# A change to a kernel

A Trainium2 kernel in raw Bass. Each change is traced through the code before it is run; then its result is given, and at the end why.

## The inputs

From the reference program:

~~~python
D_MODEL = 1024
BATCH = 1
SEQ = 512
DEPTH = 2
N_MIXERS = 2
EPS = 1e-6
ATTN_HEADS = 16
ATTN_KV_HEADS = 4
ATTN_HEAD_DIM = D_MODEL // ATTN_HEADS
ATTN_GROUP = ATTN_HEADS // ATTN_KV_HEADS
WINDOW = 128
BLOCK = 128
ROPE_THETA = 500000.0
ROPE_DIM = ATTN_HEAD_DIM // 4
Q_W = ATTN_HEADS * ATTN_HEAD_DIM
KV_W = ATTN_KV_HEADS * ATTN_HEAD_DIM
MEM_LEN = 256
MEM_HEADS = 4
MEM_HEAD_DIM = 128
MEM_W = MEM_HEADS * MEM_HEAD_DIM
LRU_WIDTH = D_MODEL
LRU_BLOCKS = 8
LRU_BLOCK_DIM = LRU_WIDTH // LRU_BLOCKS
LRU_C = 8.0
CONV_WIDTH = 4
CONV_LEFT = (CONV_WIDTH - 1) // 2
ATTN_IN_W = Q_W + 2 * KV_W + MEM_W
LRU_IN_W = 2 * LRU_WIDTH + MEM_W
MIX_OUT_W = Q_W + MEM_W
D_FF = 4 * D_MODEL
NEG = -1e30
GRID_W = 64
WIN_H_MAX = 8
WIN_W = 16
COL_BLOCK = 16
COL_SLAB = 32
NA_HEADS = 8
NA_HEAD_DIM = 64
NA_WIDTH = NA_HEADS * NA_HEAD_DIM
GLA_HEADS = 4
GLA_DK = 64
GLA_DV = 128
GLA_QK_WIDTH = GLA_HEADS * GLA_DK
GLA_V_WIDTH = GLA_HEADS * GLA_DV
GLA_GATE_RANK = 16
GLA_TAU = 16.0
def setup_inputs(seed=0):
    out = dict(first_inputs(seed))
    for name, value in second_inputs(seed + 1).items():
        if name != "x":
            out[name + "_2"] = value
    return out
def setup_inputs(seed=0):
    import zlib
    import numpy as np
    out = dict(_drawn_inputs(seed))
    spreads = {}
    factors = {'mem_norm': 7.019,
     'attn_sinks': 8.0,
     'lru_ba': 36.867,
     'lru_bx': 8.0,
     'ffn1_norm_2': 4.528,
     'na_rpb_2': 3.245,
     'na_gain_2': 16.299,
     'gla_gain_2': 27.004,
     'ffn2_norm_2': 6.389,
     'b_gate_f_2': 2.939,
     'b_gate_b_2': 2.746}
    for name, (base, spread) in spreads.items():
        noise = np.random.default_rng([zlib.crc32(name.encode()), seed]).standard_normal(out[name].shape)
        drawn = base * np.exp(spread * noise) if base else spread * noise
        out[name] = __import__('jax').numpy.asarray(drawn.astype(out[name].dtype))
    for name, factor in factors.items():
        out[name] = (out[name] * factor).astype(out[name].dtype)
    return out
~~~

## The kernel

This version passes the check below. Parts that the changes do not touch are left out, as marked.

~~~python
import itertools
import math
import numpy as np
import concourse.bass as bass
from concourse import mybir
F32 = mybir.dt.float32
F32R = mybir.dt.float32r
I32 = mybir.dt.int32
U8 = mybir.dt.uint8
ALU = mybir.AluOpType
ACT = mybir.ActivationFunctionType
AX_X = mybir.AxisListType.X
P = 128
D = 1024
DT = D // P
S = 512
SB = S // P
MEM = 256
DEPTH = 2
# ... lines 20 to 22 left out
WIN_HEADS, WIN_KV, WIN_GROUP, WIN_D = 16, 4, 4, 64
MEM_HEADS, MEM_D = 4, 128
CONV = 4
ROWS, COLS = 8, 64
CB = 16
SLAB_C = 32
NCB = COLS // CB
# ... lines 30 to 33 left out
SLAB_T = 16
BANK = 512
# ... lines 36 to 43 left out
NA_OFF = [int(np.clip(j * CB - 8, 0, COLS - SLAB_C)) - j * CB for j in range(NCB)]
# ... lines 45 to 49 left out
    def __init__(self, name, kind, slabs, tiles, blocks, layer=None, group=None, norm=None, next_norm=None, src=None,
                 alpha=None, last=False, tile0=0):
        self.name, self.kind, self.slabs, self.tiles, self.blocks = name, kind, slabs, tiles, blocks
        self.ktiles = tiles // blocks
        self.layer, self.group, self.src, self.alpha, self.tile0 = layer, group, src, alpha, tile0
        self.norm = norm
        self.next_norm = next_norm
        self.last = last
# ... lines 58 to 100 left out
for _p, _next in zip(PHASES, PHASES[1:] + [None]):
# ... lines 102 to 106 left out
BY_NAME = {_p.name: _p for _p in PHASES}
MEM_SLAB = BY_NAME["memk0"].at["slab"]
MEM_SLABS = 8
IN_TILES = (10, 8, 0, 2, 4, 6, 12, 14)
GATED_TILES = (12, 13, 14, 15, 8, 9, 10, 11, 16, 17, 18, 19, 0, 1, 4, 5, 20, 21, 22, 23, 2, 3, 6, 7)
# ... lines 112 to 121 stand in the diff
KEYS = 1
SUB = 64
CODES = 32
GLINK = 2
SPREAD = (4, 5, 2, 3)
# ... lines 127 to 136 left out
def program(nc, a, out):
    def sem(name):
        return nc.alloc_semaphore(name)
    base = 16512
    KB = 1024
# ... lines 142 to 148 left out
    w_hi = at("w_hi", [2, SLAB_T * P], F32R, o_spl)
    w_lo = at("w_lo", [2, SLAB_T * P], F32R, o_spl + 16 * KB)
    eps_ones = at("eps_ones", [P], F32, o_mem)
    mk = [at(f"mk{l}", [MEM_HEADS, MEM], F32, o_mem + 8 * l * KB) for l in range(DEPTH)]
    mv = [at(f"mv{l}", [MEM // P, MEM_HEADS * MEM_D], F32, o_mem + (8 * l + 4) * KB) for l in range(DEPTH)]
# ... lines 154 to 157 left out
    mem_hi = at("mem_hi", [DT, MEM], F32R, o_big + 48 * KB)
    mem_lo = at("mem_lo", [DT, MEM], F32R, o_big + 72 * KB)
# ... lines 160 to 201 left out
    nk = at("nk", [4, S], F32, o_big + 56 * KB)
# ... lines 203 to 221 left out
    ident = const("ident", [P])
# ... lines 223 to 231 left out
    tmp = const("tmp", [2, S])
# ... lines 233 to 240 left out
    rec = const("rec", [4])
# ... lines 242 to 257 left out
    ps = nc.alloc_psum_tensor("ps", [P, 8, BANK], F32)
# ... lines 259 to 267 left out
    lo_done = sem("lo_done")
    mm_done = sem("mm_done")
    evac = sem("evac")
    mv_mm = sem("mv_mm")
# ... lines 272 to 292 left out
    r_ready = sem("r_ready")
    silu_done = sem("silu_done")
    hval = sem("hval")
# ... lines 296 to 301 stand in the diff
    sm_ready = sem("sm_ready")
    exp_done = sem("exp_done")
    esink_done = sem("esink_done")
    pt_psum = sem("pt_psum")
# ... lines 306 to 313 stand in the diff
    ot_ready = sem("ot_ready")
    rope_step = sem("rope_step")
    rope_sc = sem("rope_sc")
# ... lines 317 to 319 left out
    rope_done = sem("rope_done")
# ... lines 321 to 401 left out
    Q = 4
    EV0 = 2 * Q
    def wait_all_dense(eng, slab):
        eng.wait_ge(evac, EV0 + Q * slab)
    class Unit:
        pass
    def window_units():
        us = []
        for pair, half, b in itertools.product(range(2), range(2), range(SB)):
            u = Unit()
            kbs = [k for k in (b - 1, b, b + 1) if 0 <= k < SB]
            u.nk, u.d, u.kind, u.wide, u.nh, u.s_bank = len(kbs), WIN_D, "window", True, 4, 0
            k0 = kbs[0] * P
            heads = [(g, 2 * half + i) for g in range(2) for i in range(2)]
            u.q = [proj[g * WIN_D:(g + 1) * WIN_D, pair * 4 + i, b * P:(b + 1) * P] for g, i in heads]
            u.k = [proj[g * WIN_D:(g + 1) * WIN_D, 8 + pair, k0:k0 + u.nk * P] for g, i in heads]
            u.mask = win_mask[:, (kbs[0] - b + 1) * P:(kbs[0] - b + 1 + u.nk) * P]\
                .unsqueeze(1).to_broadcast([P, 2, u.nk * P])
# ... lines 420 to 426 stand in the diff
            u.lo = mixA_lo[:, t0:t0 + 2, b * P:(b + 1) * P]
            us.append(u)
        return us
    def memory_units(l):
        us = []
        q0, nh = ((12, 4), (16, 2))[l]
        hi, lo, t0 = ((mixA_hi, mixA_lo, 8), (mixM_hi, mixM_lo, 0))[l]
        for b, h0 in itertools.product(range(SB), range(0, MEM_HEADS, nh)):
            u = Unit()
            u.nk, u.d, u.kind, u.layer, u.nh = MEM // P, MEM_D, "memory", l, nh
            u.q = [proj[:, q0 + h0 + i, b * P:(b + 1) * P] for i in range(nh)]
            u.k = [mk[l][:, h0 + i, :] for i in range(nh)]
# ... lines 439 to 448 left out
        us = []
# ... lines 450 to 473 left out
    SECTIONS = {"window": window_units() + memory_units(0), "mem1": memory_units(1),
                "near0": near_units(0), "near1": near_units(1)}
    un = fin = 0
    for name, us in SECTIONS.items():
# ... lines 478 to 482 left out
    def score_sb(u):
        if u.n < 2:
            return sc_first[u.n][:]
        rows = sc_n if u.kind == "near" else sc_m if u.kind == "memory" and u.layer else sc
        return rows[:, u.n % 2, :, 0:u.nk * P]
    def turned(u):
        if u.kind == "memory" and u.layer:
            return pt_m[:, u.n % 2].rearrange("p b h k -> p b (h k)")
        return (pt_n if u.kind == "near" else pt)[:, u.n % 2, 0:u.nk, :]
    def turned_ps(u):
        if u.nh == 2:
# ... lines 494 to 499 stand in the diff
        return ps[:, u.s_bank:u.s_bank + u.nh // 2, :].rearrange("p b (h k) -> p (b h) k", h=2)
    def score_pieces(u, i):
# ... lines 502 to 514 stand in the diff
        return o_all[:, u.j, :] if u.kind == "near" else tmp[:, u.f % 2, :]
    def out_sb(u):
        o = out_row(u)
        return o[:, u.half * 256:u.half * 256 + 256] if u.kind == "near" else o[:, 0:u.ntile * P]
    NVT = {}
    NVT["window"], NVT["gla0"], NVT["near0"], NVT["gla1"], NVT["near1"] = 0, 2, 2 + 2, 2 + 6, 2 + 8
    OUT2_AT = [BY_NAME[f"out2_{l}"].at["slab"] for l in range(DEPTH)]
    GATED_AT = [BY_NAME[f"in2_{l}"].at["slab"] for l in range(DEPTH)]
    def gated_tile(t):
        n = GATED_TILES[t]
        if n >= 20:
            return (nq, nk)[n % 4 // 2][:, 2 + n % 2, :]
        return (nq, nk, nv, gqk, gv)[n // 4][:, n % 4, :]
# ... lines 528 to 541 left out
    def _(sp):
# ... lines 543 to 549 left out
        sp.dma_start(ident[:], a["ident"]).then_inc(const_in, 16)
        sp.dma_start(na_mask[:], a["na_mask"]).then_inc(const_in, 16)
        for p in PHASES:
            w = p.tiles * P
            if p.name == "in1_1":
                sp.wait_ge(o_psum, SECTIONS["window"][-1].n + 1)
                sp.dma_start(wg_lru[:], a["gates"][:, 0:4].rearrange("p n w -> p n w")).then_inc(wg_in[0], 16)
                for j in range(p.slabs):
                    s = MIX_IN + j
                    sp.wait_ge(lo_done, s - 1)
# ... lines 560 to 564 left out
            with sp.Fori(1 if p.name == "in1_0" else 0, p.slabs // 2) as i:
                for q in range(2):
                    sp.wait_ge(lo_done, 2 * i + (p.at["slab"] + q - 1))
# ... lines 568 to 574 left out
    def _(pool):
        pool.memset(neg_half[:], -0.5).then_inc(half_set, 1)
        def rope_halves(n):
# ... lines 578 to 581 left out
            pool.wait_ge(evac, EV0 + Q * (n + 2))
            t0 = ROPE_TILES[2 * n]
            for lane in (0, WIN_D):
                for to, src in ((lane, lane + 8), (lane + 8, lane)):
# ... lines 586 to 591 stand in the diff
            return (DT - 1) * (n - 1) - 4 * (n > gained(MIX_NEXT))
        def squares(n, wait, own=DT):
            pool.wait_ge(ss_mm, n)
# ... lines 595 to 647 left out
        def exponents(l):
            pool.wait_ge(gs_done, l + 1)
            for s, H in enumerate(STEPS):
# ... lines 651 to 654 left out
                for part in range(2):
                    to = dec[:, decay_slot(s), part].rearrange("p f s -> p (f s)").rearrange("p (n u h) -> p n u h", u=2, h=H)
# ... lines 657 to 665 left out
        def near(l):
# ... lines 667 to 669 left out
            def bias(u):
                off = NA_OFF[u.j] + 16
# ... lines 672 to 683 left out
            pool.wait_ge(evac, EV0 + Q * (GATED_AT[l] + 4))
# ... lines 685 to 690 left out
                                            [:, :, c0:c0 + SLAB_C])
                last.then_inc(vg_ready, 1)
            for u in us[2:]:
# ... lines 694 to 699 stand in the diff
                squares(n, lambda m: pool.wait_ge(evac, 3 * m + half_out(0, 0)), 4)
                for b in range(4):
                    pool.wait_ge(half_sq, b + 1)
                    pool.wait_ge(ssq_ready, 4 + b + DT * n)
                    pool.tensor_tensor(ssq[:], ssq[:], tmp[:, b % 2, :], ALU.add).then_inc(ssq_ready, 1)
# ... lines 705 to 709 left out
            if p.kind == "resid" and p.last:
                e = Q // p.blocks
                n, wait = gained(p.next_norm), lambda m: pool.wait_ge(evac, e * m + (EV0 + Q * p.at["slab"] + e))
                if p.name in ("out2_0", "out2_1"):
                    wait = lambda m: pool.wait_ge(evac, m + (EV0 + Q * (p.at["slab"] + 2) + 1))
# ... lines 715 to 718 left out
    TERMS = ((0, 0), (0, 1), (1, 0))
    @blk.tensor
    def _(pe):
# ... lines 722 to 734 left out
        def memory_sums():
            pe.wait_ge(mem_sq_done, 1)
            pe.matmul(ps[:, 6, 0:MEM], ones[:], mem_sq[:, 0, :], start=True, stop=True).then_inc(mem_ss, 1)
# ... lines 738 to 751 left out
        def product(p, src, ready=None, base_ready=0, rms=None):
            s0 = p.at["slab"]
            def slab(i, q, between=None):
                pe.wait_ge(lo_done, 2 * i + (s0 + q + 1))
                if not (isinstance(i, int) and s0 + 2 * i + q < 2):
                    pe.wait_ge(evac, 2 * Q * i + (EV0 + Q * (s0 + q - 1)))
                order = [(b, k) for b in range(p.blocks) for k in range(p.ktiles)]
                for b, k in order:
# ... lines 760 to 763 left out
                    to = ps[:, 2 * q + b, :]
# ... lines 765 to 767 left out
                    if k == p.ktiles - 1:
                        last.then_inc(mm_done, Q // p.blocks)
# ... lines 770 to 788 left out
        def first_out(q, k0, k1):
            s = MEM_SLAB + MEM_SLABS + q
            if k0 == 0:
# ... lines 792 to 798 stand in the diff
                                     (mixA_hi, mixA_lo)[xp][:, k, :], start=(k == 0 and m == 0),
                                     stop=(k == 11 and m == 2))
            if k1 == 12:
                last.then_inc(mm_done, Q)
        def gated_out(l, m):
# ... lines 804 to 806 left out
            if b == 0:
                pe.wait_ge(lo_done, s + 1)
            if m < 2:
                pe.wait_ge(evac, EV0 + Q * OUT2_AT[l])
            else:
                pe.wait_ge(evac, EV0 + Q * OUT2_AT[l] + m - 1)
# ... lines 813 to 817 left out
            last.then_inc(mm_done, 1)
        def near_out(p):
            l, s0 = p.layer - 2, p.at["slab"] + 2
            by_row = dict(j=NCB, r=ROWS)
            pe.wait_ge(ot_ready, SECTIONS[f"near{l}"][-1].f + 1)
            for m in range(DT):
                q, b = m // 4, m % 4
                if b == 0:
                    pe.wait_ge(lo_done, s0 + q + 1)
                if m == 6:
                    pe.wait_ge(evac, EV0 + Q * s0)
                to = ps[:, m, :].rearrange("p (r j c) -> p r j c", j=NCB, c=CB)
                for k in range(4):
                    t = (b * 4 + k) * P
                    parts = (mixN_hi[:, k, :].rearrange("p (j r c) -> p r j c", **by_row),
                             mixN_lo[:, :, k, :].rearrange("p j (r c) -> p r j c", r=ROWS))
                    for n, (wp, xp) in enumerate(TERMS):
# ... lines 835 to 867 stand in the diff
                pe.wait_ge(s_read, u.n)
            if u.kind == "memory" and u.layer == 0:
# ... lines 870 to 887 stand in the diff
                for i in range(u.nh):
                    last = pe.transpose(turned_ps(u)[:, kb, i * P:(i + 1) * P],
                                        score_sb(u)[:, i, kb * P:(kb + 1) * P], ident[:])
            last.then_inc(pt_psum, 1)
        def weigh(u):
            pe.wait_ge(pt_ready, u.n + 1)
            if u.n:
                pe.wait_ge(o_ready, u.n)
            for i in range(u.nh):
                for kb in range(u.nk):
                    last = pe.matmul(ps[:, u.o_bank, u.o_col + i * u.d:u.o_col + (i + 1) * u.d],
# ... lines 899 to 914 stand in the diff
                                     turned(u)[:, kb, 2 * g * P:2 * (g + 1) * P], start=(kb == 0), stop=(kb == u.nk - 1))
            last.then_inc(o_psum, 1)
        def turn_out(u):
            if u.kind == "near":
                pe.wait_ge(on_ready, u.nf + 1)
            else:
                pe.wait_ge(o_ready, u.n + 1)
            if u.f:
                pe.wait_ge(ot_ready, u.f)
            for t in range(u.ntile):
                last = pe.transpose(ps[:, u.ot_bank, u.ot_col + t * P:u.ot_col + (t + 1) * P],
                                    out_row(u)[:, t * P:(t + 1) * P], ident[:])
            last.then_inc(ot_psum, 1)
        def attention(us):
# ... lines 929 to 934 stand in the diff
                    scores(us[n + 2])
                if n in OUT_FILL and n + 2 >= len(us):
# ... lines 937 to 944 stand in the diff
                    weigh(u)
                if n in OUT_FILL and n + 2 < len(us):
                    first_out(*OUT_FILL[n])
# ... lines 948 to 950 left out
            pe.wait_ge(ot_ready, us[-1].f + 1)
        def half_slab(s, b, bank, ready=None):
            for k in range(DT):
                if ready is not None:
# ... lines 955 to 960 left out
            last.then_inc(mm_done, Q // 2)
        def gated(p):
# ... lines 963 to 965 left out
            def block(t):
                s, b = s0 + 2 + t // 2, t % 2
                if b == 0:
                    pe.wait_ge(lo_done, s + 1)
                if t < 2:
                    pe.wait_ge(gy_done, 2 * l + 2)
                else:
                    pe.wait_ge(evac, EV0 + Q * (s - 1) + Q // 2 * (b + 1))
                half_slab(s, b, 6 + b)
            def levels(j):
                s = j - 1
                if j == 0:
                    pe.wait_ge(gprep, l + 1)
                    pe.wait_ge(evac, EV0 + Q * (s0 + 2))
# ... lines 980 to 1011 left out
            def turn_gated():
                pe.wait_ge(evac, EV0 + Q * (s0 + 6))
# ... lines 1014 to 1133 left out
        def first_projection(p):
# ... lines 1135 to 1144 left out
            for j in range(p.slabs):
# ... lines 1146 to 1149 left out
                bank = 2 * (j % 2)
                if j == p.slabs - 1:
                    bank = 6
# ... lines 1153 to 1264 left out
        def gate_products(l, norm):
# ... lines 1266 to 1268 left out
            for d in range(2):
                for f in range(2):
                    for b in range(SB):
                        row, col = slice(CODES * b, CODES * (b + 1)), (2 * d + f) * P
# ... lines 1273 to 1300 left out
    def _(act):
        def split_high(s, q, w, i=0, stride=0):
            act.wait_ge(slab_in[q], 16 * (s // 2 + 1) + 8 * stride * i)
            if not (isinstance(i, int) and s < 2):
                act.wait_ge(mm_done, Q * (s - 1) + Q * stride * i)
            act.activation(w_hi[:, q, 0:w], w_raw[:, q, 0:w], ACT.Copy).then_inc(hi_done, 1)
        def pick(t, j):
            return t[:, bass.ds(j, 1), :].rearrange("p a s -> p (a s)")
        def each_slab(p, epilogue, first=0, after=None):
            s0, n2 = p.at["slab"], p.slabs // 2
            w = max(p.tiles, p.next_tiles) * P
            def body(i, split):
                for q in range(2):
                    ahead = p.name == "out1_0" and isinstance(i, int) and i == q == 0
                    if ahead:
                        act.wait_ge(slab_in[0], 16 * (s0 // 2 + 2))
                        act.wait_ge(mm_done, Q * (s0 + 1))
                        for n, done in enumerate((out_hi, hi_done)):
                            h = slice(6 * P * n, 6 * P * (n + 1))
                            act.activation(w_hi[:, 0, h], w_raw[:, 0, h], ACT.Copy).then_inc(done, 1)
# ... lines 1321 to 1336 left out
        def epilogue(p):
            s0 = p.at["slab"]
            def relu2(i, q):
                for b in range(2):
                    j = 4 * i + (2 * q + b)
                    act.wait_ge(hval, j + (p.at["hid"] + 1))
                    act.activation(pick(hid_hi, j), tmp[:, b, :], ACT.Copy).then_inc(hid_h, 1)
            def swiglu(i, q):
                j = 2 * i + q
                act.wait_ge(evac, 2 * Q * i + (EV0 + Q * (s0 + q) + 2))
                act.activation(tmp[:, 0, :], tmp[:, 0, :], ACT.Silu).then_inc(silu_done, 1)
                act.wait_ge(hval, j + (p.at["hid"] + 1))
                act.activation(pick(hid_hi, j), tmp[:, 1, :], ACT.Copy).then_inc(hid_h, 1)
            def resid(i, q):
                if not p.last or p.next_norm == NORMS - 1:
                    return
                for b in range(p.blocks):
                    m = 2 * p.blocks * i + (p.blocks * q + b)
                    act.wait_ge(evac, 2 * Q * i + (EV0 + Q * (s0 + q) + Q // p.blocks * (b + 1)))
                    act.wait_ge(vec_in, 16)
                    g = vec[:, bass.ds(m + (VEC["norm"] + DT * p.next_norm), 1)]
                    act.activation(pick(xg_hi, m), pick(x, m), ACT.Copy, scale=g).then_inc(xg_h, 1)
# ... lines 1359 to 1370 left out
        def memory_high():
            for k in range(DT):
                act.wait_ge(mem_g, k + 1)
                act.activation(mem_hi[:, k, :], mem_raw[:, k, :], ACT.Copy).then_inc(mem_h, 1)
        def first_tables(slab):
# ... lines 1376 to 1380 left out
            if slab == 2:
# ... lines 1382 to 1385 left out
                act.activation(mem_rms, ps[:, 6, 0:MEM], ACT.Sqrt, bias=eps_c[:], scale=1.0 / D).then_inc(mem_rt, 1)
# ... lines 1387 to 1391 left out
        def exponentials(u, n):
            s_ = score_sb(u)
            act.wait_ge(nm_ready, u.n + 1)
            if n >= 2:
                act.wait_ge(rec_done, u.n - 1)
            for i in range(u.nh):
                last = act.activation(s_[:, i, :], s_[:, i, :], ACT.Exp, bias=nmx[:, u.n % 2, i:i + 1],
                                      accum_out=rowsum[:, u.n % 2, i:i + 1])
            last.then_inc(exp_done, 1)
            if u.kind == "window":
                act.wait_ge(sm_ready, u.n + 1)
                act.activation(esink[:, u.n % 2, :], smx[:, u.n % 2, :], ACT.Exp).then_inc(esink_done, 1)
        def take_turned(u, n):
            act.wait_ge(pt_psum, u.n + 1)
            if n >= 2:
# ... lines 1407 to 1434 stand in the diff
            for n, dst in enumerate(dsts):
                act.wait_ge(vt_psum, n0 + n + 1)
                act.activation(dst, ps[:, 4 + n % 2, :], ACT.Copy).then_inc(vt_ready, 1)
        def mixer():
            lam = lam_s
            def split(s):
                split_high(s, s % 2, SLAB_T * P)
# ... lines 1442 to 1486 left out
            def high(n):
                act.wait_ge(y_done, n + 1)
                act.activation(mixL_hi[:, n, :], l_y[:, n % 2, :], ACT.Copy).then_inc(y_hi, 1)
            def next_high(h, b):
                m = 4 * h + b
                act.wait_ge(evac, half_out(h, b))
                if h:
                    if b >= 2:
                        act.wait_ge(ssq_ready, DT * gained(MIX_NEXT) + 3 + b)
                    act.activation(tmp[:, b % 2, :], x[:, m, :], ACT.Square).then_inc(half_sq, 1)
                act.activation(xg_hi[:, m, :], x[:, m, :], ACT.Copy, scale=v("norm", DT * MIX_NEXT + m)).then_inc(xg_h, 1)
# ... lines 1498 to 1535 left out
        def gated(p):
# ... lines 1537 to 1570 left out
            def turned_gated(half):
                act.wait_ge(vt_psum, NVT[f"gla{l}"] + half + 1)
                bank = turn_bank(half)
# ... lines 1574 to 1583 left out
            def turned_values(j):
                act.wait_ge(vt_psum, NVT[f"near{l}"] + j + 1)
                bank = (2, 4)[j % 2]
# ... lines 1587 to 1692 left out
    def _(dve):
        def pick(t, j):
            return t[:, bass.ds(j, 1), :].rearrange("p a s -> p (a s)")
        def split_low(s, q, w, i=0, stride=0):
            dve.wait_ge(hi_done, (s + 1) + stride * i)
            dve.tensor_tensor(w_lo[:, q, 0:w], w_raw[:, q, 0:w], w_hi[:, q, 0:w].bitcast(F32), ALU.subtract)\
                .then_inc(lo_done, 1)
# ... lines 1700 to 1719 left out
        def epilogue(p):
# ... lines 1721 to 1725 left out
            def first_scaled(i, q):
                j, us = 2 * i + q, SECTIONS["window"]
                bank = 6 if j == p.slabs - 1 else 2 * q
# ... lines 1729 to 1736 left out
            def buffers_free(i, q):
                dve.wait_ge(lo_done, 2 * i + (s0 + q + 2))
            def relu2(i, q):
                buffers_free(i, q)
                for b in range(2):
                    block_done(i, q, b)
                    dve.tensor_tensor(tmp[:, b, :], ps[:, 2 * q + b, :], r_bc[:], ALU.mult).then_inc(evac, Q // 2)
# ... lines 1744 to 1752 left out
            def swiglu(i, q):
                j = 2 * i + q
                buffers_free(i, q)
                for b in range(2):
                    block_done(i, q, b)
                    dve.tensor_tensor(tmp[:, b, :], ps[:, 2 * q + b, :], r_bc[:], ALU.mult).then_inc(evac, Q // 2)
                read(i, q, 1)
                dve.wait_ge(silu_done, j + (p.at["swi"] + 1))
                dve.tensor_tensor(tmp[:, 1, :], tmp[:, 0, :], tmp[:, 1, :], ALU.mult).then_inc(hval, 1)
# ... lines 1762 to 1764 left out
            def resid(i, q):
                bank = 2 * q
                if p.name == "out1_0" and isinstance(i, int) and i == 0:
                    bank = 6 + q
# ... lines 1769 to 1773 left out
                if p.name == "out1_0" and isinstance(i, int) and i == q == 0:
# ... lines 1775 to 1778 left out
                    dve.tensor_tensor(w_lo[:, 0, 6 * P:12 * P], w_raw[:, 0, 6 * P:12 * P],
                                      w_hi[:, 0, 6 * P:12 * P].bitcast(F32), ALU.subtract).then_inc(lo_done, 1)
# ... lines 1781 to 1821 left out
        def first_tables(slab):
# ... lines 1823 to 1831 left out
            if slab == 3:
                memory_gains()
            if slab == 4:
# ... lines 1835 to 1851 stand in the diff
                dve.wait_ge(pt_psum, u.n - 1)
            s_ = score_sb(u)
            if u.kind == "near":
                dve.wait_ge(bias_ready, u.bias)
            if u.wide:
                for g in range(2):
                    last = dve.scalar_tensor_tensor(out=s_[:, 2 * g:2 * g + 2, :], in0=score_ps(u)[:, g], scalar=u.scale,
                                                    in1=u.mask, op0=ALU.mult, op1=ALU.add)
            elif u.mask is not None:
                last = dve.scalar_tensor_tensor(out=s_, in0=score_ps(u), scalar=u.scale, in1=u.mask, op0=ALU.mult,
                                                op1=ALU.add)
            else:
                last = dve.tensor_scalar(s_, score_ps(u), u.scale, None, ALU.mult)
            last.then_inc(s_read, 1)
            dve.wait_ge(s_read, u.n + 1)
            dve.tensor_reduce(mx[:, 0:u.nh], s_, AX_X, ALU.max).then_inc(mx_done, 1)
            dve.wait_ge(mx_done, u.n + 1)
            if n >= 2:
                dve.wait_ge(exp_done, u.n - 1)
                if u.kind == "window":
                    dve.wait_ge(esink_done, u.n - 1)
            if u.kind == "window":
                sinks = nsink[:, u.sink:u.sink + 4]
                dve.scalar_tensor_tensor(out=nmx[:, u.n % 2, :], in0=mx[:], scalar=-1.0, in1=sinks, op0=ALU.mult,
                                         op1=ALU.min).then_inc(nm_ready, 1)
                dve.wait_ge(nm_ready, u.n + 1)
                dve.tensor_tensor(smx[:, u.n % 2, :], nmx[:, u.n % 2, :], sinks, ALU.subtract)\
                    .then_inc(sm_ready, 1)
            else:
                dve.tensor_scalar(nmx[:, u.n % 2, 0:u.nh], mx[:, 0:u.nh], -1.0, None, ALU.mult).then_inc(nm_ready, 1)
# ... lines 1882 to 1902 stand in the diff
            dve.tensor_tensor(out_sb(u).rearrange("p (h d) -> p h d", h=u.nh),
                              ps[:, u.o_bank, u.o_col:u.o_col + u.nh * u.d].rearrange("p (h d) -> p h d", h=u.nh),
                              rec[:, 0:u.nh].unsqueeze(2).to_broadcast([P, u.nh, u.d]), ALU.mult).then_inc(o_ready, 1)
        def near_var(u):
            dve.wait_ge(nss_done, u.nf + 1)
            dve.tensor_scalar(nvar[:], nss[:], 1.0 / (NA_HEADS * NA_D), EPS, ALU.mult, ALU.add).then_inc(nvar_done, 1)
        def near_scale(u):
            dve.wait_ge(npow_done, u.nf + 1)
            dve.wait_ge(o_ready, u.n + 1)
            dve.tensor_scalar(out_row(u), out_row(u), npow[:], None, ALU.mult).then_inc(on_ready, 1)
        def finish(u, between=None):
            dve.wait_ge(ot_psum, u.f + 1)
            src = ps[:, u.ot_bank, u.ot_col:u.ot_col + u.ntile * P]
            if u.kind == "near":
                parts = [(src[:, t * P:(t + 1) * P], u.hi[t], u.lo[t],
                          v("na_gain", 4 * (u.nf // NCB) + t)) for t in range(4)]
                for s_, hi, lo, g in parts:
                    last = dve.tensor_scalar(hi, s_, g, None, ALU.mult)
# ... lines 1921 to 1927 stand in the diff
                last.then_inc(ot_ready, 1)
# ... lines 1929 to 1959 stand in the diff
        rope_n = [0]
        def rope_link(ins):
            rope_n[0] += 1
# ... lines 1963 to 1986 left out
        def rope(n):
# ... lines 1988 to 1991 left out
            dve.tensor_tensor(tmp[:, n % 2, :], rope_r[:, n % 2, :], rope_sin[:], ALU.mult).then_inc(rope_t, 1)
# ... lines 1993 to 1995 left out
            dve.tensor_tensor(tile, tile, tmp[:, n % 2, :], ALU.add).then_inc(rope_done, 1)
# ... lines 1997 to 2018 left out
        def mixer():
# ... lines 2020 to 2026 left out
            def read(s, bank, tile):
                for b in range(2):
                    dve.wait_ge(mm_done, Q * s + Q // 2 * (b + 1))
# ... lines 2030 to 2156 left out
        def gate_logits(l):
            dve.wait_ge(z_mm, l + 1)
            for d in range(2):
                for f in range(2):
                    col = (2 * d + f) * P
# ... lines 2162 to 2180 left out
        def gated(p):
# ... lines 2182 to 2185 left out
            def evict(t):
                dve.wait_ge(mm_done, Q * s0 + Q // 2 * (t + 1))
                bank = t if t < 4 else 6 + t % 2
                to, src, r = gated_tile(t), ps[:, bank, :], r_bc[:]
                if GATED_TILES[t] < 4:
                    to = to.rearrange("p (j r c) -> p r j c", r=ROWS, **shape)
                    src, r = (v_.rearrange("p (r j c) -> p r j c", **shape) for v_ in (src, r))
# ... lines 2193 to 2208 left out
            def place(j):
                s = j - 1
                for half in range(2):
                    dve.wait_ge(a_psum, places + 2 * j + half + 1)
                    bank, heads = level_bank(j, half), slice(2 * half, 2 * half + 2)
                    src = ps[:, bank:bank + 2, :]
# ... lines 2215 to 2235 left out
            def scale(half):
                dve.wait_ge(gr_mm, 2 * l + half + 1)
                dve.wait_ge(gy_raw, 2 * l + half + 1)
                bank, h = SPREAD[2 * half], slice(2 * half, 2 * half + 2)
# ... lines 2240 to 2543 left out
~~~

## The check

Each version is built for the chip and then run in the instruction-level simulator with its race detector on. The run must end, and the outputs must be finite and agree with the reference within bounds. A version can fail by a data race, a semaphore race, a deadlock, NaN or inf, wrong values, a read of memory that it has not written, or a refusal by the build. The simulator fills memory that was never written with NaN and refuses most reads of bytes that still belong to an earlier tile.

## Change 1, to the kernel above

~~~diff
--- before.py
+++ after.py
@@ -112,10 +112,9 @@
 NEAR_BLOCKS = ((16, 17), (18, 19)) + ((),) * 6
 NEAR_OUT = ((), (), (0,), (1,), (2,), (3,), (4,), (5,))
 ROPE_TILES = (8, 9, 0, 1, 2, 3, 4, 5, 6, 7)
-MEM_UNITS = (0, 3, 7, 8, 11, 12, 15, 16)
-MEM_SPLITS = {0: 2, 3: 3, 8: 4, 11: 6, 12: 7, 16: 8, 17: 9}
-MEM_AHEAD = {11: 5}
-OUT_FILL = {17: (0, 0, 4), 18: (0, 4, 8), 19: (1, 0, 4)}
+WINDOWS = 16
+MEM_SPLITS = {1: 2, 3: 3, 7: 4, 8: 5, 9: 6, 11: 7, 15: 8, 16: 9}
+OUT_FILL = {16: (0, 0, 3), 17: (0, 3, 6), 18: (0, 6, 8), 19: (1, 0, 4)}
 STEPS = [256, 128] + LEVELS
 NSTEP = len(STEPS)
 NPROD = NSTEP + 1
@@ -296,6 +295,7 @@
     hid_h = sem("hid_h")
     hid_ready = sem("hid_ready")
     s_ready = sem("s_ready")
+    s_part = sem("s_part")
     s_read = sem("s_read")
     mx_done = sem("mx_done")
     nm_ready = sem("nm_ready")
@@ -306,8 +306,8 @@
     pt_ready = sem("pt_ready")
     o_psum = sem("o_psum")
     den_done = sem("den_done")
-    rec_read = sem("rec_read")
     rec_done = sem("rec_done")
+    norm_done = sem("norm_done")
     o_ready = sem("o_ready")
     ot_psum = sem("ot_psum")
     ot_hi = sem("ot_hi")
@@ -420,7 +420,7 @@
             u.scale = WIN_D ** -0.5
             u.v = [[vtok_w[:, kb, (2 * pair + g) * WIN_D:(2 * pair + g + 1) * WIN_D] for g in range(2)] for kb in kbs]
             u.sink = (2 * pair + half) * 4
-            u.pt_bank, u.o_bank, u.o_col, u.ot_bank, u.ot_col = 4, 7, 0, 7, 256
+            u.pt_bank, u.o_bank, u.o_col = 4, 7, 0
             u.last, u.ntile = True, 2
             t0 = 4 * pair + 2 * half
             u.hi = mixA_hi[:, t0:t0 + 2, b * P:(b + 1) * P]
@@ -494,6 +494,8 @@
             return ps[:, u.pt_bank, :].rearrange("p (b c) -> p b c", b=u.nk)
         return ps[:, u.pt_bank:u.pt_bank + u.nk, :]
     def score_ps(u):
+        if u.wide and u.nk == 3:
+            return ps[:, 0:3, :].rearrange("p b k -> p (b k)").rearrange("p (g h k) -> p g h k", g=2, h=2)
         if u.wide:
             return ps[:, 0:4, :].rearrange("p (g b) k -> p g (b k)", g=2)[:, :, 0:2 * u.nk * P]\
                 .rearrange("p g (h k) -> p g h k", h=2)
@@ -502,13 +504,17 @@
         w = u.nk * P
         if not u.wide:
             return [(u.s_bank + i // 2, i % 2 * w, 0, w)]
-        a, b = i % 2 * w, (i % 2 + 1) * w
-        cuts = [a] + [c for c in (BANK,) if a < c < b] + [b]
-        return [(i // 2 * 2 + c // BANK, c % BANK, c - a, d - c) for c, d in zip(cuts, cuts[1:])]
+        if u.nk == 2:
+            return [(i // 2 * 2, i % 2 * w, 0, w)]
+        a, b = i * w, (i + 1) * w
+        cuts = [a] + [c for c in (BANK, 2 * BANK) if a < c < b] + [b]
+        return [(c // BANK, c % BANK, c - a, d - c) for c, d in zip(cuts, cuts[1:])]
     def score_order(u):
         pieces = [(i, piece) for i in range(u.nh) for piece in score_pieces(u, i)]
         if u.kind == "memory":
             return pieces
+        if u.nk == 3:
+            return [pieces[n] for n in (2, 5, 0, 3, 1, 4)]
         half = len(pieces) // 2
         return [piece for pair in zip(pieces[:half], pieces[half:]) for piece in pair]
     def out_row(u):
@@ -586,6 +592,12 @@
                     pool.dma_start(rope_r[to:to + 8, :, :], proj[src:src + 8, t0:t0 + 2, :]).then_inc(rope_in, 16)
         for n in range(len(ROPE_TILES) // 2):
             rope_halves(n)
+        def normalise(u):
+            pool.wait_ge(rec_done, u.n + 1)
+            s_ = score_sb(u)
+            for i in range(u.nh):
+                last = pool.tensor_scalar(s_[:, i, :], s_[:, i, :], rec[:, i:i + 1], None, ALU.mult)
+            last.then_inc(norm_done, 1)
         def tile(m):
             return x[:, bass.ds(m, 1), :].rearrange("p a s -> p (a s)")
         def sq_base(n):
@@ -694,6 +706,8 @@
                 bias(u)
             for j in range(NCB):
                 inv_root(NCB * l + j)
+        for u in SECTIONS["window"][:WINDOWS]:
+            normalise(u)
         for p in PHASES:
             if p.name == "out1_1":
                 n = gained(MIX_NEXT)
@@ -792,7 +806,7 @@
                 pe.wait_ge(lo_done, s + 1)
                 if q == 0:
                     pe.wait_ge(evac, EV0 + Q * s)
-                    pe.wait_ge(ot_ready, SECTIONS["window"][15].f + 1)
+                    pe.wait_ge(ot_ready, SECTIONS["window"][WINDOWS - 1].f + 1)
             for k in range(k0, k1):
                 for m, (wp, xp) in enumerate(TERMS):
                     last = pe.matmul(ps[:, 6 + q, :], (w_hi, w_lo)[wp][:, q, k * P:(k + 1) * P],
@@ -835,33 +849,33 @@
                         last = pe.matmul(to, (w_hi, w_lo)[wp][:, q, t:t + P], parts[xp],
                                          start=(k == 0 and n == 0), stop=(k == 3 and n == 2))
                 last.then_inc(mm_done, 1)
-        def memory_slab(n):
+        def memory_half(t):
+            n, h = t // 2, t % 2
             s, l, part = MEM_SLAB + n, n // 4, n % 4
-            pe.wait_ge(evac, EV0 + Q * s)
+            pe.wait_ge(evac, EV0 + Q * s + Q // 2 * h)
+            to = ps[:, 3, 0:MEM]
             if part < 2:
                 pe.wait_ge(mem_ready, DT)
                 pe.wait_ge(lo_done, s + 1)
-                for b in range(2):
-                    for k in range(DT):
-                        for m, (wp, xp) in enumerate(TERMS):
-                            t = (b * DT + k) * P
-                            last = pe.matmul(ps[:, 6, b * MEM:(b + 1) * MEM], (w_hi, w_lo)[wp][:, part, t:t + P],
-                                             (mem_hi, mem_lo)[xp][:, k, :], start=(k == 0 and m == 0),
-                                             stop=(k == DT - 1 and m == 2))
-                last.then_inc(mm_done, Q)
+                for k in range(DT):
+                    for m, (wp, xp) in enumerate(TERMS):
+                        at_ = (h * DT + k) * P
+                        last = pe.matmul(to, (w_hi, w_lo)[wp][:, part, at_:at_ + P], (mem_hi, mem_lo)[xp][:, k, :],
+                                         start=(k == 0 and m == 0), stop=(k == DT - 1 and m == 2))
+                last.then_inc(mm_done, Q // 2)
                 return
             m = part - 2
-            pe.wait_ge(lo_done, MEM_SLAB + 4 * l + 4)
             for q in range(2):
+                pe.wait_ge(lo_done, MEM_SLAB + 4 * l + 3 + q)
                 for k in range(4):
-                    kk = 4 * q + k
+                    kk, at_ = 4 * q + k, k * BANK + h * MEM
                     for n_, (wp, xp) in enumerate(TERMS):
-                        last = pe.matmul(ps[:, 6, :], (mem_hi, mem_lo)[xp][:, kk, m * P:(m + 1) * P],
-                                         (w_hi, w_lo)[wp][:, q, k * BANK:(k + 1) * BANK],
+                        last = pe.matmul(to, (mem_hi, mem_lo)[xp][:, kk, m * P:(m + 1) * P],
+                                         (w_hi, w_lo)[wp][:, q, at_:at_ + MEM],
                                          start=(kk == 0 and n_ == 0), stop=(kk == 7 and n_ == 2))
-                if m:
+                if m and h:
                     last.then_inc(mm_done, Q)
-            if not m:
+            if not (m and h):
                 last.then_inc(mv_mm, 1)
         def scores(u):
             if u.n:
@@ -870,18 +884,24 @@
                 pe.wait_ge(evac, EV0 + Q * (MEM_SLAB + 4))
             if u.n == 8:
                 pe.wait_ge(rope_done, 10)
-            for i, (bank, col, off, n) in score_order(u):
+            shared = u.wide and u.nk == 3
+            for at_, (i, (bank, col, off, n)) in enumerate(score_order(u)):
                 o, keys = ps[:, bank, col:col + n], u.k[i]
+                if shared and at_ == 3:
+                    pe.wait_ge(s_part, sum(w.nk == 3 for w in SECTIONS["window"][:u.n + 1]))
                 if u.kind == "near":
                     o = o.rearrange("p (r c) -> p r c", c=SLAB_C)
                 else:
                     keys = keys[:, off:off + n]
                 last = pe.matmul(o, u.q[i], keys, start=True, stop=True)
+                if shared and at_ == 0:
+                    last.then_inc(s_part, 1)
             last.then_inc(s_ready, 1)
         def turn_probs(u):
-            pe.wait_ge(exp_done, u.n + 1)
-            if u.kind == "window" and u.nk == 3:
-                pe.wait_ge(evac, EV0 + Q * (MEM_SLAB + sum(m < u.n for m in MEM_UNITS)))
+            if u.kind == "window":
+                pe.wait_ge(norm_done, u.n + 1)
+            else:
+                pe.wait_ge(exp_done, u.n + 1)
             if u.n:
                 pe.wait_ge(pt_ready, u.n)
             for kb in range(u.nk):
@@ -899,16 +919,9 @@
                                      turned(u)[:, kb, i * P:(i + 1) * P], u.v[kb][i], start=(kb == 0), stop=(kb == u.nk - 1))
             last.then_inc(o_psum, 1)
         def weigh_window(u):
-            pe.wait_ge(rec_done, u.n + 1)
+            pe.wait_ge(pt_ready, u.n + 1)
             if u.n:
-                pe.wait_ge(o_ready, u.n)
-            for i in range(2):
-                for g in range(2):
-                    h = 2 * g + i
-                    last = pe.matmul(ps[g * WIN_D:(g + 1) * WIN_D, u.ot_bank, u.ot_col + i * P:u.ot_col + (i + 1) * P],
-                                     rec[:, h:h + 1].to_broadcast([P, WIN_D]), ident[:], start=True, stop=True)
-            last.then_inc(ot_psum, 1)
-            pe.wait_ge(pt_ready, u.n + 1)
+                pe.wait_ge(ot_ready, u.n)
             for kb in range(u.nk):
                 for g in range(2):
                     last = pe.matmul(ps[g * WIN_D:(g + 1) * WIN_D, u.o_bank, u.o_col:u.o_col + 2 * P], u.v[kb][g],
@@ -929,6 +942,7 @@
             for u in us[:2]:
                 if us is not SECTIONS["window"]:
                     scores(u)
+            memory_half(0)
             for n, u in enumerate(us):
                 turn_probs(u)
                 if n + 2 < len(us):
@@ -937,8 +951,8 @@
                     first_out(*OUT_FILL[n])
                 if n and us[n - 1].kind == "memory":
                     turn_out(us[n - 1])
-                if n in MEM_UNITS:
-                    memory_slab(MEM_UNITS.index(n))
+                if 1 <= n < WINDOWS:
+                    memory_half(n)
                 if u.kind == "window":
                     weigh_window(u)
                 else:
@@ -1407,28 +1421,11 @@
                 act.wait_ge(o_psum, u.n - 1)
             act.activation(turned(u), turned_ps(u), ACT.Copy).then_inc(pt_ready, 1)
         def attention(us):
-            if us is not SECTIONS["window"]:
-                exponentials(us[0], 0)
             for n, u in enumerate(us):
-                alone = u.kind == "window" and n not in MEM_UNITS
-                if alone:
-                    take_turned(u, n)
                 if n + 1 < len(us):
                     exponentials(us[n + 1], n + 1)
-                if not alone:
-                    take_turned(u, n)
-                if us is SECTIONS["window"] and n in MEM_AHEAD:
-                    split = MEM_SLAB + MEM_AHEAD[n]
-                    split_high(split, split % 2, SLAB_T * P)
-                if u.kind == "window":
-                    act.wait_ge(o_psum, u.n + 1)
-                    if n:
-                        act.wait_ge(o_ready, u.n)
-                    else:
-                        act.wait_ge(rope_done, 10)
-                    act.activation(tmp[:, 1, 0:2 * P], ps[:, u.ot_bank, u.ot_col:u.ot_col + 2 * P], ACT.Copy)\
-                        .then_inc(rec_read, 1)
-                if us is SECTIONS["window"] and n in MEM_SPLITS:
+                take_turned(u, n)
+                if n in MEM_SPLITS:
                     split = MEM_SLAB + MEM_SPLITS[n]
                     split_high(split, split % 2, SLAB_T * P)
         def values(dsts, n0):
@@ -1835,17 +1832,19 @@
                 memory_low()
             if slab == 6:
                 rope(8)
-        def memory_slab(n):
+        def memory_half(t):
+            n, h = t // 2, t % 2
             s, l, part = MEM_SLAB + n, n // 4, n % 4
-            if part == 2:
-                dve.wait_ge(mv_mm, l + 1)
+            src = ps[:, 3, 0:MEM]
+            if part < 2:
+                dve.wait_ge(mm_done, Q * s + Q // 2 * (h + 1))
+                dve.tensor_copy(mk[l][:, 2 * part + h, :], src).then_inc(evac, Q // 2)
+                return
+            if part == 3 and h:
+                dve.wait_ge(mm_done, Q * (s + 1))
             else:
-                dve.wait_ge(mm_done, Q * (s + 1))
-            if part < 2:
-                dve.tensor_copy(mk[l][:, 2 * part:2 * part + 2, :].rearrange("p h k -> p (h k)"), ps[:, 6, :])\
-                    .then_inc(evac, Q)
-            else:
-                dve.tensor_copy(mv[l][:, part - 2, :], ps[:, 6, :]).then_inc(evac, Q)
+                dve.wait_ge(mv_mm, 3 * l + 2 * (part - 2) + h + 1)
+            dve.tensor_copy(mv[l][:, part - 2, h * MEM:(h + 1) * MEM], src).then_inc(evac, Q // 2)
         def front(u, n):
             dve.wait_ge(s_ready, u.n + 1)
             if n >= 2:
@@ -1882,21 +1881,23 @@
         def inverse_window(u):
             dve.wait_ge(exp_done, u.n + 1)
             dve.wait_ge(esink_done, u.n + 1)
+            if u.n:
+                dve.wait_ge(rec_done, u.n)
             dve.tensor_tensor(den[:], rowsum[:, u.n % 2, :], esink[:, u.n % 2, :], ALU.add).then_inc(den_done, 1)
             dve.wait_ge(den_done, u.n + 1)
+            if u.n:
+                dve.wait_ge(norm_done, u.n)
             dve.reciprocal(rec[:], den[:]).then_inc(rec_done, 1)
         def finish_window(u):
-            dve.wait_ge(rec_read, u.n + 1)
             dve.wait_ge(o_psum, u.n + 1)
-            o = tmp[:, 0, 0:2 * P]
-            dve.tensor_tensor(o, ps[:, u.o_bank, u.o_col:u.o_col + 2 * P], tmp[:, 1, 0:2 * P], ALU.mult).then_inc(o_ready, 1)
+            o = ps[:, u.o_bank, u.o_col:u.o_col + 2 * P].rearrange("p (t q) -> p t q", t=2)
+            dve.tensor_copy(u.hi, o).then_inc(o_ready, 1)
             dve.wait_ge(o_ready, u.n + 1)
-            o = o.rearrange("p (t q) -> p t q", t=2)
-            dve.tensor_copy(u.hi, o).then_inc(ot_hi, 1)
-            dve.wait_ge(ot_hi, u.f + 1)
             dve.tensor_tensor(u.lo, o, u.hi.bitcast(F32), ALU.subtract).then_inc(ot_ready, 1)
         def back(u):
             dve.wait_ge(exp_done, u.n + 1)
+            if u.n == WINDOWS:
+                dve.wait_ge(norm_done, WINDOWS)
             dve.reciprocal(rec[:, 0:u.nh], rowsum[:, u.n % 2, 0:u.nh]).then_inc(rec_done, 1)
             dve.wait_ge(rec_done, u.n + 1)
             dve.wait_ge(o_psum, u.n + 1)
@@ -1921,7 +1922,7 @@
                 last.then_inc(ot_hi, 1)
                 if between is not None:
                     between()
-                dve.wait_ge(ot_hi, u.f + 1)
+                dve.wait_ge(ot_hi, u.f + 1 - WINDOWS)
                 for s_, hi, lo, g in parts:
                     last = dve.scalar_tensor_tensor(out=lo, in0=s_, scalar=g, in1=hi.bitcast(F32), op0=ALU.mult,
                                                     op1=ALU.subtract)
@@ -1929,31 +1930,23 @@
             else:
                 s_ = src.rearrange("p (t q) -> p t q", t=u.ntile)
                 dve.tensor_copy(u.hi[0], s_).then_inc(ot_hi, 1)
-                dve.wait_ge(ot_hi, u.f + 1)
+                dve.wait_ge(ot_hi, u.f + 1 - WINDOWS)
                 dve.tensor_tensor(u.lo[0], s_, u.hi[0].bitcast(F32), ALU.subtract).then_inc(ot_ready, 1)
         def attention(us):
-            for n, u in enumerate(us[:2]):
-                if us is not SECTIONS["window"]:
-                    front(u, n)
-            if us is SECTIONS["window"]:
-                inverse_window(us[0])
+            inverse_window(us[0])
             for n, u in enumerate(us):
+                if n + 1 < WINDOWS:
+                    inverse_window(us[n + 1])
                 if n + 2 < len(us):
                     front(us[n + 2], n + 2)
-                if us is SECTIONS["window"] and n in MEM_AHEAD:
-                    split = MEM_SLAB + MEM_AHEAD[n]
-                    split_low(split, split % 2, SLAB_T * P)
-                if us is SECTIONS["window"] and n in MEM_UNITS:
-                    memory_slab(MEM_UNITS.index(n))
-                if u.kind == "window":
+                if n < WINDOWS:
+                    memory_half(n)
                     finish_window(u)
-                    if us[n + 1].kind == "window":
-                        inverse_window(us[n + 1])
                 else:
                     back(u)
-                    if n and us[n - 1].kind != "window" and us[n - 1].last:
+                    if n > WINDOWS:
                         finish(us[n - 1])
-                if us is SECTIONS["window"] and n in MEM_SPLITS:
+                if n in MEM_SPLITS:
                     split = MEM_SLAB + MEM_SPLITS[n]
                     split_low(split, split % 2, SLAB_T * P)
             finish(us[-1])
~~~

### Trace

1. Hunks in order.
- Constants: `MEM_UNITS` and `MEM_AHEAD` go, `WINDOWS = 16` arrives, and `MEM_SPLITS` and `OUT_FILL` are new.
- Semaphores: `s_part` and `norm_done` in, `rec_read` out.
- Window units lose `ot_bank, ot_col`.
- `score_ps`, `score_pieces`, `score_order`: nk==3 scores packed in banks 0-2.
- Pool: `normalise` scales `score_sb(u)` by `rec`.
- `first_out` waits on unit 15's `f`, the same unit as before.
- PE: `memory_half` in bank 3, columns 0:256. `scores` uses `s_part`, and `turn_probs` waits `norm_done`.
- `weigh_window` drops the reciprocal matmuls, along with `ot_psum`, and waits `ot_ready`.
- ACT `attention` is simplified, with the copy into `tmp` gone.
- DVE: `memory_half`, `inverse_window`, `finish_window`, `back`, the `ot_hi` waits in `finish`, and `attention`.

2. Packed scores. With nk=3, w=384. The pieces are: 0 = head 0, bank 0, 0:384; 1 = head 1, bank 0, 384:512; 2 = head 1, bank 1, 0:256; 3 = head 2, bank 1, 256:512; 4 = head 2, bank 2, 0:128; 5 = head 3, bank 2, 128:512. Heads 0 and 1 contract on partitions 0:64, heads 2 and 3 on 64:128, so bank 1 is written from two row tiles. The Trainium skill's PSUM page warns that different row tiles may not write one bank at the same time. The order is 2, 5, 0, 3, 1, 4. Piece 2 increments `s_part`, and position 3 waits for the number of nk==3 units so far (unit 1: 1, unit 2: 2, unit 5: 3). The wait stands ahead of piece 3 and is met only by piece 2's completion. Banks 0 and 2 each see a single row tile. For nk=2, the heads lie in banks 0 and 2, which agrees with `score_ps`.

3. Memory halves, counts, with M = MEM_SLAB and Q = 4. PE runs t=0 before the loop, then t=n for n=1..15. Its evac wait is EV0+4M+2t, and DVE adds 2 per half, so bank 3 is rewritten only after the previous read. `mm_done`: t=0,1 give 4(M+1); t=2,3 give 4(M+2); t=7 gives 4(M+3) after q=0 and 4(M+4) after q=1. Then t=9 gives 4(M+5), t=11 gives 4(M+6), and t=15 gives 4(M+7) and 4(M+8). `mv_mm` gets 1 at each of t=4,5,6 and 12,13,14. DVE waits 3l+2(part-2)+h+1, which is 1, 2, 3 and then 4, 5, 6.

4. Splits. `split_high(s)` waits `mm_done` >= 4(s-1). Slab M+2 at n=1 needs 4(M+1), from t=1. M+3 at n=3 needs 4(M+2), from t=3. M+4 at n=7 needs 4(M+3), and M+5 at n=8 needs 4(M+4), both from t=7. M+6 at n=9 needs 4(M+5), M+7 at n=11 needs 4(M+6), M+8 at n=15 needs 4(M+7), and M+9 at n=16 needs 4(M+8). Each producer is issued on PE in the same trip or earlier. The readers agree: t=4 at trip 4 wants `lo_done` M+3 and M+4, and t=12 wants M+7 and M+8.

5. Can normalisation race? `normalise(u)` waits `rec_done` u.n+1, after DVE's `inverse_window` waited for `exp_done`. `rec` is overwritten only after `norm_done` u.n, and `back` waits `norm_done` 16 at unit 16. `front` for n+2 waits `pt_psum` u.n-1 before it rewrites the slot, and those transposes follow `norm_done`. Pool touches SBUF only, on the same partitions throughout. Nothing is open here.

6. Window cycle, middle trip n=5. PE: `turn_probs(5)` needs `norm_done` 6, which needs `rec_done` 6, issued in DVE's trip 4. DVE trip 5: `inverse_window(6)` needs `exp_done` 7, from ACT's trip 5, whose `nm_ready` 7 came from `front(6)` in DVE's trip 4. Next `front(7)` needs `scores(7)`, issued after `turn_probs(5)`. Then come `memory_half(5)` and `finish_window(5)`, with PE's `weigh_window(5)` behind `ot_ready` 5. The trip moves forward.

7. Which waits went with the removed block in `weigh_window`? It held `last.then_inc(ot_psum, 1)`, one per window unit. The remaining printed increment of `ot_psum` is in `turn_out`, which is called only for memory units in this section. After the change sixteen windows add 0 to it.

8. The reader is `finish(u)`, whose first line is `dve.wait_ge(ot_psum, u.f + 1)`. That line lies between two hunks and is not altered; the hunks' line numbers leave no room for a hidden edit there. What is `u.f` of unit 16? The numbering lines are left out, but printed lines fix it. Each window has `u.last` True. The old `finish_window` waited `ot_hi` >= `u.f + 1` with one increment per window. The new `finish` waits `ot_hi` >= `u.f + 1 - WINDOWS`, with the first increment coming from unit 16. So windows hold f=0..15 and unit 16 has f=16.

9. Run the memory tail. PE n=17: `turn_out(us[16])` waits `o_ready` 17, from `back(16)`, and `ot_ready` 16, from the windows, then raises `ot_psum` from 0 to 1. DVE n=17 runs `back(17)`, then `finish(us[16])`, since 17 > 16, and waits `ot_psum` >= 17. PE n=18: `turn_out(us[17])` waits `ot_ready` >= 17, which only `finish(us[16])` can give. DVE is stopped at 17 > 1 and PE at 17 > 16. Even without the PE wait, the section's four memory units could bring `ot_psum` only to 4. In the old kernel the sixteen window increments made this exactly 16+1.

10. The neighbouring `ot_hi` count is right: windows no longer raise it, and `finish(16)` would wait 16+1-16 = 1. So one of the two semaphores that lost window increments was rebased and the other was not.

11. Remaining places. `finish_window` reads bank 7 twice and writes `u.hi` then `u.lo`, with `o_ready` waited between them. `weigh_window` of the next unit waits `ot_ready`, so that bank is safe. `first_out` waits `lo_done` M+9, from the split at n=15, and its pieces 0-3, 3-6, 6-8 cover k=0..7. The memory units' own banks are in left-out lines.

12. Weighing. The windows run through with no race found in the printed lines. At unit 16's `finish`, DVE would wait for `ot_psum` 17 while it holds 1, on every schedule, and PE would stop on `ot_ready`. The forecast is a hang in the first attention section; a bank clash from the unseen memory bank numbers is only a remote alternative.

Verdict before the run: it deadlocks (chance of passing: 3 in 100).

### Result

The version deadlocked.

~~~text
DeadlockException: Deadlock detected!
simulate(): machine quiescent with 17 timeline(s) still parked — deadlock:
  Core 0: DVE waits for PE, PE waits for DVE.
  The program has branches, so an instruction said to be still to come may never run.
  Core 0: DVE is stuck at I-14579 (TensorCopy, kernel.py:1932): ot_psum (Sem156) is 1 and must be >= 17. PE I-3143 (Matmult, kernel.py:938) would add 1, but comes 3 instructions after I-3140, where PE is stuck; 18 more instructions would add to it.
  Core 0: PE is stuck at I-3140 (Matmult, kernel.py:938): ot_ready (Sem158) is 16
~~~

## Trying a fix

Steps 8 to 10 found it: the first line of `finish` is where DVE's `TensorCopy` stands, `ot_psum` 1 against 17. PE's line, cut after "is 16", is `turn_out(us[17])` wanting `ot_ready` 17. The repair subtracts `WINDOWS` there, as both `ot_hi` waits already do.

~~~diff
--- before.py
+++ after.py
@@ -1913,5 +1913,5 @@
             dve.tensor_scalar(out_row(u), out_row(u), npow[:], None, ALU.mult).then_inc(on_ready, 1)
         def finish(u, between=None):
-            dve.wait_ge(ot_psum, u.f + 1)
+            dve.wait_ge(ot_psum, u.f + 1 - WINDOWS)
             src = ps[:, u.ot_bank, u.ot_col:u.ot_col + u.ntile * P]
             if u.kind == "near":
~~~

Unit 16 now waits for `ot_psum` 1, which `turn_out(us[16])` gives, and every later turned unit adds one, so `finish` still follows its own transposes. `ot_ready` keeps its sixteen window increments and needs no change. The remaining risk is whatever the stop hid: the fill matmuls of `first_out` against the memory units' banks, which stand in left-out lines, or a left-out reader of `ot_psum`. The old fill already ran beside units 17 to 19, so that risk looks small. Chance of passing: 85 in 100.

The patched version passed the check.

The run confirms that rebasing this wait ends the hang; the patched version was not run on a chip. It cures the fault: the wait stands for the unit's own transposes again, with no added order, and the change is kept whole. The cause's "is where DVE's `TensorCopy` stands" is loose to the point of error: kernel.py:1932 is `dve.tensor_copy(u.hi[0], s_)`, held by the wait on the first line of `finish`. The printed code shows no other place to mend.

## Why change 1 failed

Where a semaphore's increments land in a fixed order, a wait for at least a count stands for a particular increment while its number equals the increments up to and including that one; a number above all that can still arrive is never met. The rule follows from the code's own counts. Before the change, the increment that closed the reciprocal block of `weigh_window` came once per window, so `u.f + 1` in `finish` fitted.

A chip would hang too: the debugging page of the Trainium skill lists an unsatisfiable set of semaphore waits as a cause of kernel hangs. The chip case is not run.

The trace in hindsight. Steps 7 to 9 decided it, and they hold; step 10 set the missed rebase beside the one that was made. Step 8 inferred `u.f` from the old `ot_hi` wait because the numbering lines are left out; the message bears the inference out. Steps 11 and 12 left the memory units' banks open; the patched version passed, which settles them for the simulator only. The ordering of the two row tiles in bank 1 through `s_part` follows the PSUM page and was not run on a chip.

To carry over. When a change removes, adds or moves increments of a semaphore, recount every remaining wait on that semaphore, including waits in unedited lines between hunks. Here a rebased neighbour (`ot_hi`) did not mean that `ot_psum` was rebased.
